# A change to a kernel

A Trainium2 kernel in raw Bass. Each change is traced through the code before it is run; then its result is given, and at the end why.

## The inputs

From the reference program:

~~~python
D_MODEL = 1024
BATCH = 1
SEQ = 256
DEPTH = 2
GRID_W = 64
CTX_LEN = 256
F32 = jnp.float32
EPS = 1e-6
HY_WIDTH = 256
POOL_WINDOWS = (2, 4, 8, 16)
POOL_WIDTH = 256
POOL_GROUP = POOL_WIDTH // len(POOL_WINDOWS)
MLA_HEADS = 8
QK_NOPE = 64
QK_ROPE = 32
V_DIM = 64
Q_LORA = 384
KV_LORA = 256
MLA_WIDTH = MLA_HEADS * V_DIM
D_MIX = HY_WIDTH + POOL_WIDTH + MLA_WIDTH
IN_WIDTH = 3 * HY_WIDTH + POOL_WIDTH + Q_LORA + KV_LORA + QK_ROPE
IN_SPLITS = (3 * HY_WIDTH,
             3 * HY_WIDTH + POOL_WIDTH,
             3 * HY_WIDTH + POOL_WIDTH + Q_LORA,
             3 * HY_WIDTH + POOL_WIDTH + Q_LORA + KV_LORA)
SM_SCALE = (QK_NOPE + QK_ROPE) ** -0.5
ROPE_THETA = 10000.0
Q_BLOCK = 128
SHORT_CONV = 3
FILT_EMB = 33
FILT_BANDS = (FILT_EMB - 1) // 2
FILT_HIDDEN = 64
DECAY_TARGET = 1e-2
FAST_DECAY_PCT = 0.3
SLOW_DECAY_PCT = 1.5
D_FF = 2816
N_EXPERTS = 8
TOP_K = 2
EXPERT_FF = 2816
N_DENSE = (DEPTH + 1) // 2
N_MOE = DEPTH // 2
~~~

The reference program's inputs, by name, type and shape:

~~~text
x: float32 [1, 256, 1024]
c: float32 [1, 1024]
ctx: float32 [1, 256, 1024]
c_ctx: float32 [1024]
norm1_g: float32 [2, 1024]
norm2_g: float32 [2, 1024]
w_ada: float32 [2, 1024, 6144]
b_ada: float32 [2, 6144]
w_in: float32 [2, 1024, 1696]
hy_short_w: float32 [2, 3, 768]
hy_short_b: float32 [2, 768]
filt_w1: float32 [2, 33, 64]
filt_b1: float32 [2, 64]
filt_freq1: float32 [2, 64]
filt_w2: float32 [2, 64, 64]
filt_b2: float32 [2, 64]
filt_freq2: float32 [2, 64]
filt_w3: float32 [2, 64, 512]
hy_bias: float32 [2, 256]
pool_w: float32 [2, 4, 64, 64]
pool_scale: float32 [2, 256]
q_norm_g: float32 [2, 384]
w_uq: float32 [2, 384, 768]
kv_norm_g: float32 [2, 256]
w_ukv: float32 [2, 256, 1024]
w_out: float32 [2, 1024, 1024]
ffn_wg: float32 [1, 1024, 2816]
ffn_wu: float32 [1, 1024, 2816]
ffn_wd: float32 [1, 2816, 1024]
moe_router: float32 [1, 1024, 8]
moe_wg: float32 [1, 8, 1024, 2816]
moe_wu: float32 [1, 8, 1024, 2816]
moe_wd: float32 [1, 8, 2816, 1024]
final_g: float32 [1024]
~~~

## The kernel

This version passes the check below. Parts that the changes do not touch are left out, as marked.

~~~python
import math
from contextlib import ExitStack
import concourse.bass as bass
import numpy as np
from concourse import mybir
F32 = mybir.dt.float32
F32R = mybir.dt.float32r
U32 = mybir.dt.uint32
I32 = mybir.dt.int32
ALU = mybir.AluOpType
ACT = mybir.ActivationFunctionType
AX = mybir.AxisListType
P = 128
D = 1024
L = 256
DEPTH = 2
KD = D // P
# ... lines 18 to 28 left out
HB = INB // 2
EPS = 1e-6
FF = 2816
NE = 8
FC = FF // 256
FH = 64
FE = 33
GRAN = 2048
RING = 3
FIRST_RING = 5
# ... lines 39 to 44 stand in the diff
TWO_PI_A = 6.28125
TWO_PI_B = 2 * math.pi - TWO_PI_A
ROUND = 1.5 * 2 ** 23
LAST = (NE, NE + 2, NE + 4, NE + 6)
KEPT = NE - 1
EMPTY = KEPT * CAP
PAR = {}
# ... lines 52 to 57 left out
def ffn_order():
    order = []
    for s in range(FC):
        order += [("gu", s, 0), ("gu", s, 1)]
        if s:
            order.append(("d", s - 1, 0))
    return order + [("d", FC - 1, 0)]
# ... lines 65 to 107 left out
def build(nc, io, table):
    with ExitStack() as ctx:
        def sb(name, shape, dt=F32):
            return ctx.enter_context(nc.sbuf_tensor(name, shape, dt))
        XT = sb("XT", [P, KD, 512])
# ... lines 113 to 134 left out
        expert_i = sb("expert_i", [1, COLS], I32)
# ... lines 136 to 145 left out
        PS = ctx.enter_context(nc.psum_tensor("PS", [P, 8, 512], F32))
        def sem(name):
            return ctx.enter_context(nc.semaphore(name))
        pe_done, act_done, dve_done = sem("pe_done"), sem("act_done"), sem("dve_done")
        raw_full = [sem(f"raw_full{i}") for i in range(FIRST_RING)]
        loaded = {"wide condition": (sem("wide_condition_loaded"), 16), "condition": (sem("condition_loaded"), 32), "start": (sem("start_loaded"), 64), "x": (sem("x_loaded"), 64), "route": (sem("route_tables_loaded"), 64),
                "stored": (sem("stored"), 32)}
        for l in range(DEPTH):
            loaded[f"hy {l}"] = (sem(f"hyena_tables_loaded{l}"), 32)
            loaded[f"pool {l}"] = (sem(f"pool_tables_loaded{l}"), 32)
            loaded[f"kv {l}"] = (sem(f"key_value_weights_loaded{l}"), 16)
# ... lines 157 to 163 stand in the diff
        x_yg, x_z = sem("x_y_gated"), sem("x_spread")
        x_first_low = sem("x_first_half_low")
        x_base, x_late, x_mean = sem("x_residual_added"), sem("x_late_added"), sem("x_first_half_mean")
        x_kept, x_weighted, x_empty = sem("x_rows_kept"), sem("x_rows_weighted"), sem("x_empty_row_zero")
# ... lines 168 to 174 stand in the diff
        def reader_of(job):
            return act_done if table["count"].get("read " + job, ("act", 1))[0] == "act" else dve_done
        def bank_of(job):
            return PS[:, table["bank"][job], :]
        def A(off, *shape):
            n = int(np.prod(shape))
            assert off + n <= NA
            v = arena[:, off:off + n]
            if len(shape) == 1:
                return v
            letters = "abcd"[:len(shape)]
            kw = {c: s for c, s in zip(letters[1:], shape[1:])}
            return v.rearrange(f"p ({' '.join(letters)}) -> p {' '.join(letters)}", **kw)
# ... lines 188 to 191 left out
        Xtok = A(0, 2, D)
# ... lines 193 to 221 left out
        crow = A(9216, 2, D)
        product = [A(0, D), A(8192, D)]
# ... lines 224 to 227 left out
        qT = A(15616, HEADS, 512)
        ropeq = A(19712, 512)
        ropek = A(20224, 2, 64)
        KT = A(0, HEADS, 512)
        V = A(4096, NT, 512)
# ... lines 233 to 242 stand in the diff
        gbf = A(7168, D)
        fdiag = A(8192, 8, P)
        rt = A(11264, 64)
        xg = A(9216, KD, 256)
        htmp = A(9216, 2, D)
        kept = A(8192, 2, D)
        back = [acc, kept]
        nothing = A(19776, 512)
        gated = A(5120, D)
# ... lines 252 to 258 left out
        def shift_row(half):
            return XT[:, 2 * half:2 * half + 2, 0:256]
        def shift_wide(k):
            return XT[:, 4 + k // 2, P * (k % 2):P * (k % 2) + P]
# ... lines 263 to 266 left out
        before = A(16512, P)
# ... lines 268 to 271 left out
        def x_raw(n):
            n = n % XRING
            if n < RING:
                return raw[:, n, :]
            return more_raw[n - RING] if n < 2 * RING else wide[:, n - 2 * RING, :]
# ... lines 277 to 279 left out
        for g, (kind, e, i) in enumerate(plan):
            n = counts.get((kind, e, i), 0)
            counts[(kind, e, i)] = n + 1
            gindex[(kind, e, i, n)] = g
        NG = len(plan)
        place, use, before_it, users = [], [], [], [[] for _ in range(FIRST_RING)]
        for g in range(NG):
            p = g % FIRST_RING if g < 2 * FIRST_RING else (g - 2 * FIRST_RING) % RING
            place.append(p)
            use.append(len(users[p]) + 1)
            before_it.append(users[p][-1] if users[p] else None)
            users[p].append(g)
        whole, slot, slot_before, in_slot, splits = [], [], [], [None] * RING, 0
        for g, (kind, l, i) in enumerate(plan):
            whole.append(kind in ("ada", "dot"))
            s = None if whole[g] else splits % RING
            slot.append(s)
            slot_before.append(None if whole[g] else in_slot[s])
            if not whole[g]:
                in_slot[s] = g
                splits += 1
# ... lines 301 to 306 stand in the diff
            return PS[:, 3 if m else (3, 2, 4, 5)[q], :].rearrange("p (k c) -> p k c", c=256)
        def kept_rows(i):
            return kept[:, i % 2, 0:CAP * 8]
        def y_part(t):
            return PS[:, 4 + t // 2, 256 * (t % 2):256 * (t % 2) + 256]
        def spread_bank(i, tt, n):
            return PS[:, (0 if tt and i in LAST else 6) + n, :]
        def ahead(g, n):
            return split_order[min(split_order.index(g) + n, len(split_order) - 1)]
        def raw_at(g):
# ... lines 317 to 329 stand in the diff
            if kind == "dot":
                return io["dot"][4 * e + i - (0 if e else 20)]
            return io[kind][e, i]
        blk = ctx.enter_context(nc.Block())
        layer_streams = {0: (0, 1), 1: (1,)}
        def attention_plan(streams):
            heads = [(s, h) for s in streams for h in range(HEADS)]
            units = [(n, j) for n, (s, h) in enumerate(heads) for j in range(1 + s)]
# ... lines 338 to 349 left out
        def _(eng):
            did = Steps(table, "pe")
            state = {"next": 0, "last": [None] * 8}
            def bank(job, b=None):
# ... lines 354 to 356 left out
                if state["last"][b]:
                    eng.wait_ge(reader_of(state["last"][b]), after("read " + state["last"][b]))
# ... lines 359 to 362 left out
            def granule(g):
                eng.wait_ge(dve_done, after(f"lo {g}"))
# ... lines 365 to 386 left out
            def turn(l, n):
# ... lines 388 to 447 left out
            def keep_busy(n, b):
                if state["last"][b]:
                    eng.wait_ge(reader_of(state["last"][b]), after("read " + state["last"][b]))
# ... lines 451 to 466 left out
            def project_in(l, streams):
                sp = span(streams)
                g = gindex[("ina", l, 0, 0)]
                hi, lo = granule(g)
# ... lines 471 to 481 left out
                for ct in range(2, 6):
                    g = gindex[("ina", l, ct // 2, 0)]
                    hi, lo = granule(g)
# ... lines 485 to 492 left out
                for b in range(2):
# ... lines 494 to 497 left out
                    for half in range(2):
                        g = gindex[("inb", l, 2 * b + half, 0)]
                        hi, lo = granule(g)
                        for t in ts:
                            if l and t < 2:
                                eng.wait_ge(dve_done, after(f"hT 1 1 {4 * half + 3} 0"))
                            for k in range(4):
                                kk, s = 4 * half + k, slice(HB * k, HB * k + HB)
# ... lines 506 to 648 left out
            def attention(l, streams):
                heads, units, first = attention_plan(streams)
# ... lines 651 to 663 left out
                def turn_p(u):
# ... lines 665 to 668 left out
                    for b in range(4):
                        at = P * b if s else 256 * (b // 2) + P * (b % 2)
# ... lines 671 to 674 left out
                def pv(pair):
                    s, h = heads[2 * pair]
                    eng.wait_ge(act_done, after(f"Vs {l}"))
                    for n in (2 * pair, 2 * pair + 1):
                        eng.wait_ge(act_done, after(f"pTs {l} {first[n] + s}"))
# ... lines 680 to 705 left out
            def gates():
                for half in range(2):
                    eng.wait_ge(act_done, after("diag"))
                    o = bank(f"gate {half}", 6 + half)
                    for j in range(4):
                        i = mm(o[:, P * j:P * j + P], ones[:, :], fdiag[:, 4 * half + j, :], start=True, stop=True)
                    i.then_inc(pe_done, 1)
                    did(f"gate {half}")
            def project_out(l, streams):
                sp = span(streams)
                for j in range(KD):
                    g = gindex[("out", l, j // 2, 0)]
                    hi, lo = granule(g)
# ... lines 719 to 732 left out
            def feed_forward():
                def gate_up(b, f):
                    fs = (0, 1) if f == 0 else (f,)
                    gs = [gindex[("ffn", 0, b + j, 0)] for j in range(len(fs))]
                    ws = [granule(g) for g in gs]
                    os = [[bank(f"gu {x} {n}", 2 * (x % 2) + n) for n in range(2)] for x in fs]
                    for k in range(KD):
                        if f == 0:
                            eng.wait_ge(dve_done, after(f"hT 0 2 {k} 1"))
                        for j, x in enumerate(fs):
                            hi, lo = ws[j]
                            for n in range(2):
                                s = slice(256 * k + P * n, 256 * k + P * n + P)
                                i = split3(os[j][n], hi[:, s], lo[:, s], hT_hi[:, k, :], hT_lo[:, k, :], k == 0, k == 7)
                            if k == KD - 1:
                                i.then_inc(pe_done, 1)
                                did(f"gu {x}", f"used {gs[j]}")
                def down(b, s):
                    g = gindex[("ffn", 0, b, 0)]
                    hi, lo = granule(g)
                    for f in range(2):
                        eng.wait_ge(dve_done, after(f"hlo {2 * s + f}"))
                    for j in range(KD):
                        o = bank(f"down {s} {j}", 4 + j % 3)
                        for f in range(2):
                            q = (2 * s + f) % 4
                            cs = slice(1024 * f + P * j, 1024 * f + P * j + P)
                            i = split3(o, hi[:, cs], lo[:, cs], h_hi[:, q, :], h_lo[:, q, :], f == 0, f == 1)
                        i.then_inc(pe_done, 1)
                        did(f"down {s} {j}", f"used {g}")
# ... lines 763 to 816 left out
            def gather(m, q):
                if q == 0:
                    eng.wait_ge(x_pick, m + 1)
                    if m >= NE // 2:
                        eng.wait_ge(x_pickTs, m - NE // 2 + 1)
                if m == 0 and q == 0:
                    eng.wait_ge(x_first_low, 2)
                if m == 0 and q == 2:
                    for tt in range(2):
                        eng.wait_ge(dve_done, after(f"xlo {tt} 1"))
                if m:
                    eng.wait_ge(x_tokens, 4 * m + q)
                o = gather_bank(m, q)
                for kk in range(2):
                    k = 2 * q + kk
                    for tt in range(2):
                        mm(o[:, kk, :], hT_hi[:, k, P * tt:P * tt + P], pick[:, tt, :], start=tt == 0, stop=False)
                        last = mm(o[:, kk, :], hT_lo[:, k, P * tt:P * tt + P], pick[:, tt, :], start=False, stop=tt == 1)
                last.then_inc(x_gather, 1)
            def turn_pick(m):
                eng.wait_ge(x_tokens, 4 * m + 4)
                eng.wait_ge(x_weights, m - NE // 2 + 2)
                if m >= NE // 2:
                    eng.wait_ge(x_late, 4 * (2 * m - NE) + 4)
                for par in range(2):
                    for tt in range(2):
                        last = mm(PS[0:CAP, 3, 256 * par + P * tt:256 * par + P * tt + P],
                                  pick[:, tt, P * par:P * par + CAP].bitcast(F32), weights_of_tokens[:, 2 * par + tt, :],
                                  start=True, stop=True)
                last.then_inc(x_pickT, 1)
            def spread(i, tts):
                eng.wait_ge(x_pickTs, (i - 1) // 2 - NE // 2 + 2)
                if i > NE:
                    eng.wait_ge(x_late, 4 * (i - NE) + 2 * tts[0])
                of = (i - 1) % 2
                for n in range(2):
                    eng.wait_ge(x_yg, 2 * (i - NE) + n + 1)
# ... lines 854 to 915 stand in the diff
                for q in range(4):
                    gather(i // 2, q)
                expert_passes(i, 2)
                last_spread(i + 2)
# ... lines 920 to 970 left out
        def _(eng):
# ... lines 972 to 974 left out
            def upto(g):
                while split["next"] <= min(g, NG - 1):
# ... lines 977 to 981 left out
                    if slot_before[n] is not None:
                        eng.wait_ge(pe_done, after(f"used {slot_before[n]}"))
# ... lines 984 to 986 left out
            def condition():
                eng.wait_ge(*loaded["condition"])
                act(csil[:, :, :], cvec[:, :, :], ACT.Silu).then_inc(act_done, 1)
# ... lines 990 to 1041 left out
            def square(l, w, streams, k):
                if w == 2:
                    eng.wait_ge(dve_done, after(f"res1 {l} {k}"))
                elif l == 1:
                    eng.wait_ge(dve_done, after(f"res2 {FC - 1} {k}"))
# ... lines 1047 to 1049 left out
                act(sq[:, k % 2, sp], XT[:, k, sp], ACT.Square).then_inc(act_done, 1)
                did(f"sq {l} {w} {k}")
            def deviation(l, w, streams):
# ... lines 1053 to 1055 left out
                act(small[:, 8 + a:8 + b], bank_of(f"ss {l} {w}")[:, a:b], ACT.Sqrt, bias=epsb[:, 0:1],
                    scale=1.0 / D).then_inc(act_done, 1)
# ... lines 1058 to 1189 left out
            def attention(l, streams):
                heads, units, first = attention_plan(streams)
# ... lines 1192 to 1245 left out
            def gates():
                for half in range(2):
                    eng.wait_ge(pe_done, after(f"gate {half}"))
                    nc.scalar.copy(gbf[:, 512 * half:512 * half + 512], bank_of(f"gate {half}")).then_inc(act_done, 1)
                    did("gb", f"read gate {half}")
# ... lines 1251 to 1253 left out
            def project_out(l, streams):
# ... lines 1255 to 1257 left out
                for k in range(KD):
# ... lines 1259 to 1265 left out
                    if l:
                        act(xg[:, k, :], XT[:, k, 256:512], ACT.Copy, scale=gsc[:, 1, 1, k, 1:2]).then_inc(act_done, 1)
# ... lines 1268 to 1280 left out
            def feed_forward():
                for b, (kind, s, half) in enumerate(order):
                    if b == 0:
                        upto(gindex[("ffn", 0, 1, 0)])
                        eng.wait_ge(*loaded["wide condition"])
                        act(crow, crow, ACT.Silu).then_inc(act_done, 1)
# ... lines 1287 to 1290 left out
                    if kind == "gu":
                        f = 2 * s + half
                        eng.wait_ge(pe_done, after(f"gu {f}"))
                        if f >= 2:
                            eng.wait_ge(dve_done, after(f"h {f - 2}"))
                        act(sgf[:, f % 2, :], bank_of(f"gu {f} 0"), ACT.Silu).then_inc(act_done, 1)
                        did(f"sg {f}", f"read gu {f} 0")
                        eng.wait_ge(dve_done, after(f"h {f}"))
                        if f >= 4:
                            eng.wait_ge(pe_done, after(f"down {f // 2 - 2} {KD - 1}"))
                        nc.scalar.copy(h_hi[:, f % 4, :], hf[:, f % 2, :]).then_inc(act_done, 1)
                        did(f"hhi {f}")
                    elif s == FC - 1:
                        root_table()
                        for k in range(KD):
                            square(1, 1, (0, 1), k)
            def gathered(m, q):
                eng.wait_ge(x_gather, 4 * m + q + 1)
                nc.scalar.copy(tokens_of(m)[:, 2 * q:2 * q + 2, :], gather_bank(m, q)).then_inc(x_tokens, 1)
            def save_pick(m):
# ... lines 1311 to 1317 stand in the diff
                nc.scalar.copy(kept_rows(i)[:, 512:768], PS[:, 5, 0:256]).then_inc(x_kept, 1)
            def weigh_first(tt):
                eng.wait_ge(rows_back, 64)
# ... lines 1321 to 1343 stand in the diff
                act(small[:, 249:250], epsb[:, 0:1], ACT.Sqrt)
                for tt in range(2):
                    for n in range(2):
                        eng.wait_ge(x_late, 4 * (i - NE) + 2 * tt + n + 1)
                        if f or tt:
# ... lines 1349 to 1353 left out
                    act(small[:, 50 + tt:51 + tt], small[:, 35 + 2 * tt:36 + 2 * tt], ACT.Sqrt, bias=small[:, 52 + tt:53 + tt],
                        scale=1.0 / D).then_inc(x_root, 1)
            def further(i):
                for q in range(4):
                    gathered(i // 2, q)
# ... lines 1359 to 1361 left out
            for l in range(DEPTH):
# ... lines 1363 to 1384 left out
                else:
# ... lines 1386 to 1396 left out
                    act(small[:, 249:250], epsb[:, 0:1], ACT.Silu).then_inc(act_done, 1)
# ... lines 1398 to 1409 left out
        def _(eng):
# ... lines 1411 to 1561 left out
            def project_in(l, streams):
# ... lines 1563 to 1569 left out
                for ct in range(6):
                    upto(ahead(gindex[("ina", l, 0, 0)], ct // 2 + 1 if ct < 5 else 4))
                    if l == 0 and ct == 0:
                        eng.wait_ge(dve_done, after(f"lo {gindex[('ina', 0, 1, 0)]}"))
# ... lines 1574 to 1717 left out
            def attention(l, streams):
                heads, units, first = attention_plan(streams)
# ... lines 1720 to 1761 left out
            def add_gated(o, l, j, k, streams, name):
                for s in streams:
                    q = slice(256 * s, 256 * s + 256)
                    v.scalar_tensor_tensor(out=XT[:, k, q], in0=o[:, q], scalar=mod[:, l, j + k, s:s + 1],
                                           in1=XT[:, k, q], op0=ALU.mult, op1=ALU.add).then_inc(dve_done, 1)
# ... lines 1767 to 1802 left out
            def feed_forward():
                for b, (kind, s, half) in enumerate(order):
                    g = gindex[("ffn", 0, b, 0)]
                    upto(ahead(g, 2 if kind == "gu" else 1))
                    if kind == "gu":
                        f = 2 * s + half
                        eng.wait_ge(act_done, after(f"sg {f}"))
                        if f >= 2:
                            eng.wait_ge(act_done, after(f"hhi {f - 2}"))
                        v.tensor_tensor(hf[:, f % 2, :], bank_of(f"gu {f} 1"), sgf[:, f % 2, :], ALU.mult).then_inc(dve_done, 1)
# ... lines 1813 to 1817 left out
                    else:
                        if s == 0:
                            eng.wait_ge(dve_done, after("dots 0 23"))
                        for k in range(KD):
                            eng.wait_ge(pe_done, after(f"down {s} {k}"))
# ... lines 1823 to 1880 left out
            def token_low(tt, half):
                eng.wait_ge(act_done, after(f"xhi {tt} {half}"))
                own = slice(4 * half, 4 * half + 4), slice(P * tt, P * tt + P)
                v.tensor_tensor(hT_lo[:, own[0], own[1]],
                                htmp[:, tt, 512 * half:512 * half + 512].rearrange("p (k c) -> p k c", c=P),
                                hT_hi[:, own[0], own[1]].bitcast(F32), ALU.subtract).then_inc(dve_done, 1)
# ... lines 1887 to 1901 left out
            def plan_passes(n):
# ... lines 1903 to 1920 left out
                if n == 2:
                    v.tensor_copy(expert_f[:, 0:NE], iota8[:, :]).then_inc(dve_done, 1)
                    did("experts of slots")
                    eng.wait_ge(dve_done, after("weights of experts"))
# ... lines 1925 to 1934 left out
                if 5 <= n < 5 + COLS - NE:
                    x = n - 5
                    if x == 0:
                        eng.wait_ge(dve_done, after(f"cum {2 * NE - 1}"))
                        eng.wait_ge(dve_done, after("experts of slots"))
# ... lines 1940 to 1955 left out
                if n == 5 + COLS - NE:
# ... lines 1957 to 1963 left out
                    v.tensor_copy(expert_i[:, :], expert_f[0:1, :]).then_inc(dve_done, 1)
# ... lines 1965 to 1995 left out
            def choose_tokens(m):
                if m >= NE // 2:
                    eng.wait_ge(x_pickT, m - NE // 2 + 1)
                elif m:
                    eng.wait_ge(x_gather, 4 * m)
                for par in range(2):
                    for tt in range(2):
                        where = place_s[:, tt, 2 * m + par:2 * m + par + 1]
                        last = v.tensor_scalar(pick[:, tt, P * par:P * par + P], iota, where, None, ALU.is_equal)
                last.then_inc(x_pick, 1)
            def weigh_tokens(m):
# ... lines 2007 to 2009 left out
                for par in range(2):
                    for tt in range(2):
                        c = 2 * m + par
                        last = v.tensor_scalar(weights_of_tokens[:, 2 * par + tt, :], ident[:, :], comb_s[:, tt, c:c + 1], None,
# ... lines 2014 to 2020 stand in the diff
                else:
                    eng.wait_ge(x_base, 6)
                for n in range(2):
                    for q in (2 * n, 2 * n + 1):
                        a, c = slice(32 * q, 32 * q + 32), slice(256 * q, 256 * q + 256)
                        for t in range(BLK):
                            last = v.tensor_tensor(gated[32 * t:32 * t + 32, c], y_part(t)[a, :], gbf[a, c], ALU.mult)
                    last.then_inc(x_yg, 1)
# ... lines 2029 to 2042 left out
            def add_late(i, tt):
                for n in range(2):
                    q = slice(512 * n, 512 * n + 512)
                    eng.wait_ge(x_z, 4 * (i - NE) + (2 * n + tt if i in LAST else 2 * tt + n) + 1)
                    if i > NE:
                        eng.wait_ge(x_late, 4 * (i - NE))
# ... lines 2049 to 2082 stand in the diff
                f = (i - NE) // 2
                for tt in range(2):
                    add_late(i, tt)
                for tt in range(2):
                    eng.wait_ge(x_sq, 4 * f + 2 * tt + 1)
                    v.tensor_scalar(small[:, 52 + tt:53 + tt], small[:, 34 + 2 * tt:35 + 2 * tt], 1.0 / D, EPS, ALU.mult,
# ... lines 2089 to 2098 left out
            for l in range(DEPTH):
# ... lines 2100 to 2115 left out
                else:
# ... lines 2117 to 2128 left out
                    more = eng.value_load(second[0:1, 0:1], min_val=0, max_val=SLOTS - NE)
# ... lines 2130 to 2136 left out
        def _(eng):
            for j in range(4):
                eng.dma_start(XT[:, 2 * j:2 * j + 2, :], io["x"][:, 2 * j:2 * j + 2, :]).then_inc(loaded["x"][0], 16)
            for g, (kind, e, i) in enumerate(plan):
                w = width(kind)
                b = before_it[g]
                if b is not None and plan[b][0] == "ada":
                    eng.wait_ge(pe_done, after(f"used {b}"))
                elif b is not None and plan[b][0] == "dot":
                    eng.wait_ge(dve_done, after(f"used {b}"))
# ... lines 2147 to 2174 stand in the diff
                    further(NE + 2)
                    with eng.If(more > 4):
                        further(NE + 4)
                        eng.wait_ge(x_out, 8)
                    eng.wait_ge(x_out, 6)
# ... lines 2180 to 2186 left out
        def _(eng):
            def load(name, *pairs):
                s = loaded[name][0]
                for dst, src in pairs:
                    eng.dma_start(dst, src).then_inc(s, 16)
# ... lines 2192 to 2196 left out
            for l in range(DEPTH):
# ... lines 2198 to 2200 left out
                if l == 0:
                    eng.wait_ge(pe_done, after(f"used {gindex[('ada', 0, 2 * BEFORE - 2, 0)]}"))
# ... lines 2203 to 2217 left out
            def token_low(tt):
                eng.wait_ge(act_done, after(f"xhi {tt} 0"))
                own = slice(P * tt, P * tt + P)
                nc.gpsimd.tensor_tensor(hT_lo[:, 0:4, own], htmp[:, tt, 0:512].rearrange("p (k c) -> p k c", c=P),
                                        hT_hi[:, 0:4, own].bitcast(F32), ALU.subtract).then_inc(x_first_low, 1)
            def row_of(n, tt):
                eng.indirect_dma_start(back[n][:, tt, :], None, io["rows"][:, :],
                                       bass.IndirectOffsetOnAxis(ap=idx8[:, 0, 2 * tt + n:2 * tt + n + 1],
                                                                 axis=0)).then_inc(rows_back, 16)
# ... lines 2227 to 2232 left out
            for i in range(1, NE):
                eng.wait_ge(x_kept, 2 * i)
# ... lines 2235 to 2240 left out
            for n in range(2):
                eng.wait_ge(rows_stored[n], 64 * ((KEPT + n) // 2))
# ... lines 2243 to 2246 left out
def lay(inputs):
    f = lambda n: np.asarray(inputs[n])
    c = np.ascontiguousarray
    io = {}
    io["x"] = c(np.concatenate([f("ctx")[0], f("x")[0]], axis=0).T.reshape(KD, P, 512).transpose(1, 0, 2))
    io["cvec"] = c(np.stack([f("c_ctx"), f("c")[0]], axis=-1).reshape(KD, P, 2).transpose(1, 0, 2))
    io["crow"] = c(np.broadcast_to(np.stack([f("c_ctx"), f("c")[0]]), (P, 2, D)))
    io["ada"] = c(f("w_ada")[:1, :, :5120].reshape(1, 2, 4, P, 10, 512).transpose(0, 4, 1, 3, 2, 5).reshape(1, 20, P, GRAN))
    dot = f("w_ada").transpose(0, 2, 1).reshape(DEPTH * 24, 2, P, D).transpose(0, 2, 1, 3).reshape(DEPTH * 24, P, GRAN)
    io["dot"] = c(dot[20:])
    w_in = f("w_in")
    io["ina"] = c(w_in[:, :, :3 * HY].reshape(DEPTH, KD, P, 3, 256).transpose(0, 3, 2, 1, 4).reshape(DEPTH, 3, P, GRAN))
    a = w_in.shape[2] - ROPE
# ... lines 2260 to 2278 stand in the diff
    for i, (kind, s, half) in enumerate(ffn_order()):
        if kind == "gu":
            both = np.stack([g5[:, :, 2 * s + half], u5[:, :, 2 * s + half]], axis=2)
            ffn[0, i] = both.transpose(1, 0, 2, 3).reshape(P, GRAN)
# ... lines 2283 to 2289 stand in the diff
        lo, hi = PAR[name]
        par[:a.shape[-1], :, lo:hi] = a.reshape(DEPTH, hi - lo, a.shape[-1]).transpose(2, 0, 1)
    for name, src in (("g1", "norm1_g"), ("g2", "norm2_g"), ("bada", "b_ada"), ("qg", "q_norm_g"), ("kvg", "kv_norm_g"),
                      ("sw", "hy_short_w"), ("sb", "hy_short_b"), ("hyb", "hy_bias"), ("psc", "pool_scale")):
        put(name, f(src).reshape(DEPTH, -1, P))
    for name, src in (("b1", "filt_b1"), ("f1", "filt_freq1"), ("b2", "filt_b2"), ("f2", "filt_freq2")):
        put(name, f(src).reshape(DEPTH, 1, FH))
    io["par"] = par
    uq = f("w_uq").reshape(DEPTH, KQ, P, HEADS, NOPE + ROPE)
    uq = np.concatenate([uq, uq[..., NOPE + ROPE // 2:], uq[..., NOPE:NOPE + ROPE // 2]], axis=-1)
    io["wuq"] = c(uq.transpose(0, 2, 1, 3, 4).reshape(DEPTH, P, KQ * HEADS * P))
    ukv = f("w_ukv").reshape(DEPTH, KKV, P, HEADS, 2, NOPE)
    io["wukv"] = c(ukv.transpose(0, 2, 1, 4, 3, 5).reshape(DEPTH, P, KKV * 1024))
# ... lines 2303 to 2321 left out
    tt = (t / (L - 1)).astype(np.float32)
# ... lines 2323 to 2335 left out
    for g, win in enumerate(WINDOWS):
        for i in range(L):
            lo, hi = max(i - win // 2, 0), min(i + win // 2, L)
# ... lines 2339 to 2363 left out
        io = {k: nc.dram_tensor(f"in_{k}", v.shape, F32, kind="ExternalInput").ap() for k, v in data.items()}
# ... lines 2365 to 2370 left out
~~~

## The check

Each version is built for the chip and then run in the instruction-level simulator with its race detector on. The run must end, and the outputs must be finite and agree with the reference within bounds. A version can fail by a data race, a semaphore race, a deadlock, NaN or inf, wrong values, a read of memory that it has not written, or a refusal by the build. The simulator fills memory that was never written with NaN and refuses most reads of bytes that still belong to an earlier tile.

## Change 1, to the kernel above

~~~diff
--- before.py
+++ after.py
@@ -39,6 +39,7 @@
 BEFORE = 4
 CAP = 96
 BLK = CAP // 32
+PARTS = (1024, 1024, 768)
 XRING = 11
 SLOTS = NE + 6
 COLS = SLOTS
@@ -157,7 +158,7 @@
             loaded[f"q {l}"] = (sem(f"query_weights_loaded{l}"), 32)
         loaded["rope keys"] = (sem("rope_keys_loaded"), 16)
         x_used = sem("x_used")
-        x_silu, x_h, x_turned = sem("x_silu"), sem("x_h"), sem("x_turned")
+        x_bank, x_silu, x_h, x_turned = sem("x_bank"), sem("x_silu"), sem("x_h"), sem("x_turned")
         x_pick, x_gather = sem("x_pick"), sem("x_gather")
         x_tokens = sem("x_tokens_saved")
         x_weights, x_pickT, x_pickTs = sem("x_weights_of_tokens"), sem("x_pickT"), sem("x_pickT_saved")
@@ -168,7 +169,6 @@
         rows_stored = [sem(f"rows_stored{n}") for n in range(2)]
         empty_stored, rows_back = sem("empty_row_stored"), sem("rows_back")
         x_sq, x_root, x_inv, x_out = sem("x_squared"), sem("x_rooted"), sem("x_inverted"), sem("x_out")
-        NGR = 3 * FC
         x_full = [sem(f"x_full{i}") for i in range(XRING)]
         def after(name):
             return table["count"].get(name, (None, 1))[1]
@@ -233,10 +233,9 @@
         qtmp = A(6144, 512)
         prob = A(7936, 4, 512)
         probT = A(9984, 4, 4, 256)
-        f_turned = A(2048, 2, BLK, 64)
         weights_of_tokens = A(3584, 4, P)
-        sg = A(4096, 2, BLK, 64)
-        hh = A(4480, BLK, 64)
+        sg = A(4096, 2, 256)
+        hh = A(4608, 2, 256)
         pickT = A(10240, 2, 256)
         squares = A(4096, D)
         acc = A(5120, 2, D)
@@ -301,6 +300,7 @@
         split_order = [g for g in range(NG) if not whole[g]]
         tokens_even = wide[:, 2 * RING - 1, :].rearrange("p (k c) -> p k c", c=256)
         tokens_odd = XT[:, 0:4, :].rearrange("p a (b c) -> p (a b) c", c=256)
+        f_turned = XT[:, 4:8, :].rearrange("p a c -> p (a c)")[:, 0:1536].rearrange("p (n t c) -> p n t c", n=2, c=256)
         def tokens_of(m):
             return tokens_odd if m % 2 else tokens_even
         def gather_bank(m, q):
@@ -317,13 +317,15 @@
             return raw[:, place[g], :] if place[g] < RING else first_raw[place[g] - RING]
         order = ffn_order()
         fpos = {x: i for i, x in enumerate(order)}
-        used_after = {}
+        stream = []
         for first, n in ((0, NE), (NE, 2), (NE + 2, 2), (NE + 4, 2)):
-            for st in range(FC * first, FC * (first + n) + 1):
-                turns = [("gu", st, 0), ("gu", st, 1)] if st < FC * (first + n) else []
-                turns += [("d", st - 1, 0)] if st > FC * first else []
-                for kind, at, half in turns:
-                    used_after[at // FC, fpos[kind, at % FC, half]] = len(used_after) + 1
+            steps = [(i, b) for i in range(first, first + n) for b in range(len(PARTS))]
+            for now, last in zip(steps + [None], [None] + steps):
+                if now:
+                    stream += [now + ("gu", k) for k in range(KD)]
+                if last:
+                    stream += [last + ("d", k) for k in range(PARTS[last[1]] // 256)]
+        used_after = {x: n + 1 for n, x in enumerate(stream)}
         def width(kind):
             return 4 * HB if kind == "inb" else GRAN
         def source(kind, e, i):
@@ -854,62 +856,76 @@
                     for tt in tts:
                         mm(spread_bank(i, tt, n), pickT[0:CAP, of, P * tt:P * tt + P],
                            gated[0:CAP, 512 * n:512 * n + 512], start=True, stop=True).then_inc(x_z, 1)
-            def expert_granule(i, j):
-                eng.wait_ge(x_full[j % XRING], 16 * (NGR // XRING * i + j // XRING + 1))
-                return x_raw(j)
-            def gate_up(i, s):
+            def expert_granule(*x):
+                n = used_after[x] - 1
+                eng.wait_ge(x_full[n % XRING], 16 * (n // XRING + 1))
+                return x_raw(n)
+            def gate_up(i, b):
                 x = tokens_of(i // 2)
-                if FC * i + s >= 2:
-                    eng.wait_ge(x_h, FC * i + s - 1)
-                if s == 0 and i in LAST:
+                n = PARTS[b] // 2
+                if b == 0 and i in LAST:
                     eng.wait_ge(x_late, 4 * (i - NE) + 4)
                     eng.wait_ge(x_sq, 2 * (i - NE) + 4)
-                if s == 0:
+                if b == 0:
                     eng.wait_ge(x_tokens, 4 * (i // 2) + 4)
-                for half in range(2):
-                    w = expert_granule(i, fpos["gu", s, half])
+                for k in range(KD):
+                    w = expert_granule(i, b, "gu", k)
                     for t in range(BLK):
+                        part = BLK * (len(PARTS) * i + b) + t
+                        if k == 0 and part >= BLK:
+                            eng.wait_ge(x_h, part - BLK + 1)
                         own = slice(P * (i % 2) + 32 * t, P * (i % 2) + 32 * t + 32)
-                        for k in range(4):
-                            for c in range(4):
-                                at = 512 * k + P * c
-                                last = mm(PS[32 * c:32 * c + 32, (FC * i + s) % 2, P * t:P * t + P], x[:, 4 * half + k, own],
-                                          w[:, at:at + P], start=half == 0 and t == 0 and k == 0,
-                                          stop=half == 1 and k == 3, skip_group_check=True)
+                        for c in range(4):
+                            last = mm(PS[32 * c:32 * c + 32, t, 0:n], x[:, k, own], w[:, n * c:n * c + n], start=k == 0,
+                                      stop=k == KD - 1)
+                        if k == KD - 1 and t < BLK - 1:
+                            last.then_inc(x_bank, 1)
+                    if k == KD - 1:
+                        last.then_inc(x_bank, 1)
+                        eng.sem_inc(x_used, 1)
+                    else:
+                        last.then_inc(x_used, 1)
+            def down(i, b):
+                part = len(PARTS) * i + b
+                f = f_turned[:, part % 2, :, :]
+                for t in range(BLK):
+                    eng.wait_ge(x_turned, BLK * part + t + 1)
+                if b == 0 and 0 < i < NE:
+                    eng.wait_ge(x_kept, 2 * i)
+                elif b == 0 and i:
+                    eng.wait_ge(x_yg, 2 * (i - NE) + 2)
+                for k in range(PARTS[b] // 256):
+                    w = expert_granule(i, b, "d", k)
+                    for kk in range(2):
+                        first = b == 0 and k == 0 and kk == 0
+                        for t in range(BLK):
+                            for q in range(4):
+                                at = 1024 * kk + 256 * q
+                                last = mm(y_part(t)[32 * q:32 * q + 32, :], f[:, t, 64 * k + 32 * kk:64 * k + 32 * kk + 32],
+                                          w[:, at:at + 256], start=first and t % 2 == 0,
+                                          stop=b == len(PARTS) - 1 and k == PARTS[b] // 256 - 1 and kk == 1,
+                                          skip_group_check=True)
                     last.then_inc(x_used, 1)
-            def down(i, s):
-                w = expert_granule(i, fpos["d", s, 0])
-                f = f_turned[:, (FC * i + s) % 2, :, :]
-                eng.wait_ge(x_turned, FC * i + s + 1)
-                if s == 0 and 0 < i < NE:
-                    eng.wait_ge(x_kept, 2 * i)
-                elif s == 0 and i:
-                    eng.wait_ge(x_yg, 2 * (i - NE) + 2)
-                for b in range(2):
-                    for t in range(BLK):
-                        for q in range(4):
-                            at = 1024 * b + 256 * q
-                            last = mm(y_part(t)[32 * q:32 * q + 32, :], f[:, t, 32 * b:32 * b + 32], w[:, at:at + 256],
-                                      start=s == 0 and b == 0 and t % 2 == 0, stop=s == FC - 1 and b == 1,
-                                      skip_group_check=True)
-                last.then_inc(x_used, 1)
             def expert_passes(first, n):
+                def beside(i, turn):
+                    if i > NE and i not in LAST and turn in (2, 4):
+                        spread(i, (turn // 4,))
+                    if i % 2 and i + 1 < NE and 1 <= turn <= 4:
+                        gather(i // 2 + 1, turn - 1)
+                    if i % 2 == 0 and turn == 3 and i + 2 >= NE:
+                        turn_pick(i // 2)
+                    if i == 0 and turn == 2:
+                        gates()
                 for i in range(first, first + n):
-                    for s in range(FC):
-                        gate_up(i, s)
-                        if s:
-                            down(i, s - 1)
+                    for b in range(len(PARTS)):
+                        gate_up(i, b)
+                        beside(i, 2 * b)
+                        if b:
+                            down(i, b - 1)
                         elif i > first:
-                            down(i - 1, FC - 1)
-                        if i > NE and i not in LAST and s in (2, 4):
-                            spread(i, (s // 4,))
-                        if i % 2 and i + 1 < NE and s in (3, 5, 7, 9):
-                            gather(i // 2 + 1, (s - 3) // 2)
-                        if i % 2 == 0 and s == 6 and i + 2 >= NE:
-                            turn_pick(i // 2)
-                        if i == 0 and s == 2:
-                            gates()
-                down(first + n - 1, FC - 1)
+                            down(i - 1, len(PARTS) - 1)
+                        beside(i, 2 * b + 1)
+                down(first + n - 1, len(PARTS) - 1)
             def last_spread(i):
                 spread(i, (0, 1))
             def further(i):
@@ -1311,7 +1327,7 @@
                 eng.wait_ge(x_pickT, m - NE // 2 + 2)
                 nc.scalar.copy(pickT[0:CAP], PS[0:CAP, 3, :].rearrange("p (a b) -> p a b", b=256)).then_inc(x_pickTs, 1)
             def keep_rows(i):
-                eng.wait_ge(x_used, used_after[i - 1, NGR - 1])
+                eng.wait_ge(x_used, used_after[i - 1, 2, "d", 2])
                 if i > 2:
                     eng.wait_ge(rows_stored[i % 2], 64 * ((i - 1) // 2))
                 nc.scalar.copy(kept_rows(i)[:, 0:512], PS[:, 4, :]).then_inc(x_kept, 1)
@@ -1321,23 +1337,27 @@
                 act(acc[:, tt, :], acc[:, tt, :], ACT.Copy, scale=small[:, 46 + tt:47 + tt]).then_inc(x_weighted, 1)
             def expert_passes(first, n):
                 for i in range(first, first + n):
-                    for s in range(FC):
-                        step = FC * i + s
-                        eng.wait_ge(x_used, used_after[i, fpos["gu", s, 1]])
-                        gate = PS[:, step % 2, 0:P * BLK].rearrange("p (t u f) -> p t u f", u=2, f=64)[:, :, 1, :]
-                        act(sg[:, step % 2, :, :], gate, ACT.Silu).then_inc(x_silu, 1)
-                        if s == 0 and first < i < NE:
+                    for b in range(len(PARTS)):
+                        w = PARTS[b] // 4
+                        for t in range(BLK):
+                            part = BLK * (len(PARTS) * i + b) + t
+                            eng.wait_ge(x_bank, part + 1)
+                            if part > 1:
+                                eng.wait_ge(x_h, part - 1)
+                            act(sg[:, part % 2, 0:w], PS[:, t, w:2 * w], ACT.Silu).then_inc(x_silu, 1)
+                        if b == 0 and first < i < NE:
                             keep_rows(i)
-                        if i % 2 and i + 1 < NE and s in (3, 5, 7, 9):
-                            gathered(i // 2 + 1, (s - 3) // 2)
-                        if i % 2 == 0 and s == 6 and i + 2 >= NE:
+                        if i % 2 and i + 1 < NE:
+                            for q in ((0,), (1, 2), (3,))[b]:
+                                gathered(i // 2 + 1, q)
+                        if i % 2 == 0 and b == 1 and i + 2 >= NE:
                             save_pick(i // 2)
-                        if i == KEPT and s == 5:
+                        if i == KEPT and b == 1:
                             weigh_first(0)
                             weigh_first(1)
-                        if i == 0 and s == 0:
+                        if i == 0 and b == 0:
                             diagonal()
-                        if i == 0 and s == 3:
+                        if i == 0 and b == 1:
                             gates()
             def last_norm(i):
                 f = (i - NE) // 2
@@ -2014,7 +2034,7 @@
                                                ALU.mult)
                 last.then_inc(x_weights, 1)
             def gate_y(i):
-                eng.wait_ge(x_used, used_after[i - 1, NGR - 1])
+                eng.wait_ge(x_used, used_after[i - 1, 2, "d", 2])
                 if i > NE:
                     eng.wait_ge(x_z, 4 * (i - NE))
                     eng.wait_ge(x_out, (i - NE) // 2 * 2 + 2 if i % 2 else i - NE)
@@ -2049,34 +2069,33 @@
                     v.tensor_tensor(Xtok[:, tt, q], spread_bank(i, tt, n), Xtok[:, tt, q], ALU.add).then_inc(x_late, 1)
             def expert_passes(first, n):
                 for i in range(first, first + n):
-                    for s in range(FC):
-                        step = FC * i + s
-                        eng.wait_ge(x_silu, step + 1)
-                        if step:
-                            eng.wait_ge(x_turned, step)
-                        up = PS[:, step % 2, 0:P * BLK].rearrange("p (t u f) -> p t u f", u=2, f=64)[:, :, 0, :]
-                        v.tensor_tensor(hh, up, sg[:, step % 2, :, :], ALU.mult).then_inc(x_h, 1)
-                        eng.wait_ge(x_h, step + 1)
-                        if step > 1:
-                            eng.wait_ge(x_used, used_after[(step - 2) // FC, fpos["d", (step - 2) % FC, 0]])
-                        v.transpose(f_turned[:, step % 2, :, :].rearrange("p t c -> p (t c)"),
-                                    hh.rearrange("p t c -> p (t c)")).then_inc(x_turned, 1)
-                        if s == 0 and i > NE and i not in LAST:
+                    for b in range(len(PARTS)):
+                        w = PARTS[b] // 4
+                        for t in range(BLK):
+                            part = BLK * (len(PARTS) * i + b) + t
+                            eng.wait_ge(x_silu, part + 1)
+                            if part > 1:
+                                eng.wait_ge(x_turned, part - 1)
+                            v.tensor_tensor(hh[:, part % 2, 0:w], PS[:, t, 0:w], sg[:, part % 2, 0:w], ALU.mult).then_inc(x_h, 1)
+                            eng.wait_ge(x_h, part + 1)
+                            v.transpose(f_turned[:, part // BLK % 2, t, 0:w], hh[:, part % 2, 0:w]).then_inc(x_turned, 1)
+                        if b == 0 and i > NE and i not in LAST:
                             gate_y(i)
-                        if s % 2 and i in (0, 2, 4):
-                            plan_passes(5 * (i // 2) + s // 2)
-                        if i > NE and i not in LAST and s in (2, 4):
-                            add_late(i, s // 4)
-                        if i % 2 and i + 1 < NE and s == 1:
+                        if i in (0, 2, 4):
+                            for x in ((0, 1), (2, 3), (4,))[b]:
+                                plan_passes(5 * (i // 2) + x)
+                        if i > NE and i not in LAST and b:
+                            add_late(i, b - 1)
+                        if i % 2 and i + 1 < NE and b == 0:
                             choose_tokens(i // 2 + 1)
-                        if i % 2 == 0 and s == 5 and i + 2 >= NE:
+                        if i % 2 == 0 and b == 0 and i + 2 >= NE:
                             weigh_tokens(i // 2)
-                        for tt in range(2):
-                            if i == KEPT and s == 6:
+                        if i == KEPT and b == 1:
+                            for tt in range(2):
                                 add_rows(tt)
-                            if i == KEPT and s == 7:
+                            for tt in range(2):
                                 add_gate(tt)
-                            if i == KEPT and s == 8:
+                            for tt in range(2):
                                 add_residual(tt)
             def last_norm(i):
                 gate_y(i)
@@ -2147,28 +2166,29 @@
                 elif b is not None:
                     eng.wait_ge(dve_done, after(f"lo {b}"))
                 eng.dma_start(raw_at(g)[:, 0:w], source(kind, e, i)).then_inc(raw_full[place[g]], 16)
-            def expert_stream(i, expert):
-                for j in range(NGR):
-                    if i or j >= XRING:
-                        at = NGR * i + j - XRING
-                        eng.wait_ge(x_used, used_after[at // NGR, at % NGR])
-                    elif j < RING:
-                        eng.wait_ge(dve_done, after(f"lo {users[j][-1]}"))
-                    elif j < 2 * RING:
+            def expert_stream(first, n, experts):
+                for at, (i, b, kind, k) in enumerate(stream):
+                    if not first <= i < first + n:
+                        continue
+                    if at >= XRING:
+                        eng.wait_ge(x_used, at - XRING + 1)
+                    elif at < RING:
+                        eng.wait_ge(dve_done, after(f"lo {users[at][-1]}"))
+                    elif at < 2 * RING:
                         eng.wait_ge(dve_done, after("projected 1"))
                     else:
-                        eng.wait_ge(pe_done, after(f"used {in_slot[(j - 2 * RING) % RING]}"))
-                    src = io["moe"][i, j] if expert is None else io["moe"][bass.ds(expert, 1), j].rearrange(
+                        eng.wait_ge(pe_done, after(f"used {in_slot[(at - 2 * RING) % RING]}"))
+                    name, j = ("moe_d", 4 * b + k) if kind == "d" else ("moe_gu", KD * b + k) if b < 2 else ("moe_last", k)
+                    src = io[name][i, j] if experts is None else io[name][bass.ds(experts[i - first], 1), j].rearrange(
                         "a p n -> (a p) n")
-                    eng.dma_start(x_raw(j), src).then_inc(x_full[j % XRING], 16)
-            for i in range(NE):
-                expert_stream(i, None)
+                    w = 2 * PARTS[b] if kind == "gu" else GRAN
+                    eng.dma_start(x_raw(at)[:, 0:w], src).then_inc(x_full[at % XRING], 16)
+            expert_stream(0, NE, None)
             eng.wait_ge(dve_done, after("plan"))
             more = eng.value_load(second[0:1, 0:1], min_val=0, max_val=SLOTS - NE)
             def further(i):
-                for n in range(i, i + 2):
-                    expert = eng.value_load(expert_i[0:1, n:n + 1], min_val=0, max_val=NE - 1)
-                    expert_stream(n, expert)
+                experts = [eng.value_load(expert_i[0:1, n:n + 1], min_val=0, max_val=NE - 1) for n in range(i, i + 2)]
+                expert_stream(i, 2, experts)
             with eng.If(more > 0):
                 further(NE)
                 with eng.If(more > 2):
@@ -2260,19 +2280,10 @@
     inb = np.concatenate([w_in[:, :, 3 * HY:], w_in[:, :, a + ROPE // 2:], w_in[:, :, a:a + ROPE // 2]], axis=2)
     io["inb"] = c(inb.reshape(DEPTH, 2, 4, P, 2, HB).transpose(0, 4, 1, 3, 2, 5).reshape(DEPTH, 4, P, 4 * HB))
     io["out"] = c(f("w_out").reshape(DEPTH, KD, P, 4, 256).transpose(0, 3, 2, 1, 4).reshape(DEPTH, 4, P, GRAN))
-    def swiglu(wg, wu, wd):
-        n = wg.shape[0]
-        out = np.empty((n, 3 * FC, P, GRAN), wg.dtype)
-        gu = out.reshape(n, 3 * FC, P, 4, 4, 2, 64)
-        g7, u7 = (w.reshape(n, 2, 4, P, FC, 4, 64) for w in (wg, wu))
-        d6 = wd.reshape(n, FC, 4, 2, 32, D)
-        for i, (kind, s, half) in enumerate(ffn_order()):
-            if kind == "gu":
-                gu[:, i, :, :, :, 0, :] = u7[:, half, :, :, s].transpose(0, 2, 1, 3, 4)
-                gu[:, i, :, :, :, 1, :] = g7[:, half, :, :, s].transpose(0, 2, 1, 3, 4)
-            else:
-                out[:, i] = d6[:, s].transpose(0, 1, 3, 2, 4).reshape(n, P, GRAN)
-        return out
+    def gate_up(at, part):
+        wg, wu = f("moe_wg")[0][:, :, at:at + part], f("moe_wu")[0][:, :, at:at + part]
+        both = np.stack([w.reshape(NE, KD, P, 4, part // 4) for w in (wu, wg)], axis=4)
+        return both.reshape(NE, KD, P, 2 * part)
     ffn = np.empty((1, 3 * FC, P, GRAN), np.float32)
     g5, u5 = (f(w)[0].reshape(KD, P, 2 * FC, P) for w in ("ffn_wg", "ffn_wu"))
     d4 = f("ffn_wd")[0].reshape(FC, 2, P, D)
@@ -2283,7 +2294,14 @@
         else:
             ffn[0, i] = d4[s].transpose(1, 0, 2).reshape(P, GRAN)
     io["ffn"] = ffn
-    io["moe"] = swiglu(f("moe_wg")[0], f("moe_wu")[0], f("moe_wd")[0])
+    io["moe_gu"] = np.concatenate([gate_up(0, PARTS[0]), gate_up(PARTS[0], PARTS[1])], axis=1)
+    io["moe_last"] = c(gate_up(PARTS[0] + PARTS[1], PARTS[2]))
+    d, at = [], 0
+    for part in PARTS:
+        w = f("moe_wd")[0][:, at:at + part].reshape(NE, 4, part // 256, 2, 32, D).transpose(0, 2, 1, 4, 3, 5)
+        d.append(w.reshape(NE, part // 256, P, GRAN))
+        at += part
+    io["moe_d"] = np.concatenate(d, axis=1)
     io["router"] = c(f("moe_router")[0].reshape(KD, P, NE).transpose(1, 0, 2))
     par = np.zeros((P, DEPTH, NPAR), np.float32)
     def put(name, a):
~~~

### Trace

1. Hunks in order.
- `PARTS = (1024, 1024, 768)`, sum 2816 = FF.
- New semaphore `x_bank`; `NGR` removed.
- `f_turned` leaves the arena; `sg` becomes 4096..4608, `hh` 4608..5120, each [2, 256].
- `f_turned` becomes the first 1536 words of `XT[:, 4:8, :]`, shape [2, 3, 256].
- `stream` and `used_after` rebuilt, 24 gu plus 11 d granules per expert.
- PE `gate_up`/`down`/`expert_passes`: PSUM banks 0..2 (one per t), banks 4, 5 for y; `x_bank`, `x_used`, `x_h`, `x_turned`; a new `eng.sem_inc(x_used, 1)`.
- ACT: Silu per part on `x_bank`; side jobs moved.
- DVE: multiply and transpose per part; the `x_used` wait before the transpose removed; side jobs moved.
- SP `expert_stream`: ring slot `at % XRING`, sources `moe_gu`, `moe_last`, `moe_d`.
- `lay`: new layouts.

2. Stream against PE order. PE issues gate_up(0,0), gate_up(0,1), down(0,0), gate_up(0,2), down(0,1), gate_up(1,0), down(0,2). The stream lists gu of `now`, then d of `last`, which is the same order. Each granule yields one `x_used` increment. `used_after[0,0,"gu",7]` = 8, `[0,1,"gu",7]` = 16, d(0,0) = 17..20, gu(0,2) = 21..28, d(0,1) = 29..32, gu(1,0) = 33..40, d(0,2) = 41..43. Slot `n % 11` and count `16*(n//11+1)` match the SP's `x_full[at % XRING]`, with global `at` across the If groups.

3. Layout. `both` per k is (c, u, part/4); n = part/2 = 512, 512, 384; `w[:, n*c:n*c+n]` holds up then gate. ACT reads `w:2w` (gate), DVE `0:w` (up). After the 32×32 block transpose, partition 32c+j, column block 2k+kk holds feature c·part/4 + 64k + 32kk + j. `moe_d` reshape (4, k, 2, 32, D) puts the same feature at partition (c, j), column 1024·kk. For part 768: 192 = 3·2·32. Index `4*b+k` runs 0..10 over 4+4+3 granules. The values line up.

4. PSUM flags. Each t has its own bank, `start=k == 0` per quadrant c, so no two groups share a bank × quadrant; 512 fp32 fills one bank exactly. `down` keeps `start` on t = 0, 2 only; t = 1 finds its columns' bits cleared in bank 4 and overwrites.

5. Banks 0..2 reuse. `gate_up` at k = 0 waits `x_h >= part - BLK + 1`; part 3 (bank 0) waits x_h ≥ 1, the multiply of part 0, which itself waited `x_silu`. ACT read, DVE read and PE overwrite are chained. Bank 2 is also `gather_bank(0, 1)`; `gate_up(0,0)` waits `x_tokens >= 4`, after its copy. For LAST, `spread_bank` uses banks 0, 1; `last_spread` follows `down` of the last part, which waited `x_turned` of all three t.

6. `sg` and `hh`. ACT part p waits `x_h >= p-1` (multiply p−2 read the slot). DVE multiply waits `x_turned >= p-1`; transpose waits `x_h >= p+1`. 4608+512 = 5120 stops at `acc`/`gated`. `squares` overlap was present at the same base.

7. Removed `x_used` wait on `f_turned`. Transpose of step s overwrites the half read by down(s−2). PE order is gate_up(s−1), down(s−2), gate_up(s); transpose ← `x_silu` ← `x_bank` on a later matmul. The Trainium skill, "PSUM — Partial Sum Buffer", states that matmuls start and complete in program order, so the engine-attached `x_bank` increment covers down(s−2). On the new home in XT[4:7]: `tokens_odd` is XT[0:4], disjoint; `xg` copies of XT in `project_out` precede; other late XT readers lie in lines left out.

8. The new `eng.sem_inc(x_used, 1)`. At k = 7 the last matmul (t = 2, c = 3) carries `x_bank`, and `x_used` is raised by a standalone semaphore operation with no wait before it. The same skill page states that sequencer-only instructions wait only for dispatch of earlier instructions, not completion, and that an increment must be attached to the producing instruction or put on a drain. Question: who relies on this count? SP: `eng.wait_ge(x_used, at - XRING + 1)` then `dma_start(x_raw(at)...)`. For at = 18 the wait is x_used ≥ 8, slot 18 % 11 = 7, the slot of gu(0,0,k=7), n = 7. Increment 8 is the `sem_inc`. No other SP wait precedes that DMA, so the write into `wide[:, 1, :]` is unordered with the 12 matmuls reading it. This repeats at at = 26 (count 16, slot 4) and in every `gate_up`.

9. The counting side of step 8. The sequencer increment can fire while the k = 6 matmuls are still in flight. Then x_used reads 7 from increments 1..6 plus the `sem_inc`, or from 1..7. The SP wait for at = 17 is x_used ≥ 7, slot 6, issued before at = 18. That wait can be met by different increments, and in one case the DMA overwrites slot 6 under the k = 6 matmuls. With a 64-deep queue and 12 matmuls per k, several earlier counts are exposed likewise. How the detector classes an unordered sequencer increment beside engine increments, the Trainium skill does not say.

10. Side jobs, deadlock. i = 0: PE `gates` at turn 2 (after gate_up(0,1)) waits "diag", done by ACT after b = 0 Silus; ACT `gates` at b = 1. Odd i: gather(q=0) at turn 1 waits `x_pick`, given by DVE at b = 0 after its three parts, whose `x_bank` is already issued; ACT `gathered` 0 follows. q = 1 at turn 2 waits `x_tokens` of q = 0; q = 2 at turn 3 waits ACT's q = 1 after b = 1 Silus; q = 3 at turn 4 likewise, ACT copies it at b = 2. `keep_rows(i)` waits d(i−1,2,2), issued after gate_up(i,0); down(i,0) waits `x_kept >= 2i` later. `turn_pick` at turn 3 follows `weigh_tokens` at b = 0. `spread` at turn 2 needs `gate_y` (b = 0); `add_late(i,0)` at b = 1, turn 4 waits x_late + 2 from it. No cycle appears.

11. KEPT: DVE `add_rows` at b = 1 leans on ACT `weigh_first` (b = 1) ← `rows_back` ← Pool ← `keep_rows(7)` at b = 0. PE is not needed in between. `plan_passes` at i = 0, b = 0 and `weigh_tokens` bodies are partly left out.

12. Weighing. Layouts, flags and waits close. The fault on every schedule is the detached `x_used` increment. It shows as an ambiguous count at the wait x_used ≥ 7 (at = 17) and as an unordered DMA overwrite of ring slot 7 (at = 18). The increment itself comes before the DMA at `at` = 18 and lacks order against the pending engine increments and the waits, so the semaphore race is expected first, with a data race on the ring close behind.

Verdict before the run: it fails with a semaphore race (chance of passing: 22 in 100).

### Result

The version failed with a semaphore race.

~~~text
SemaphoreRace: PE (I-4503) increments semaphore 123:x_used from 7 to 8 and is not ordered after SP (I-18444)'s wait for it >= 1, which can be met by PE (I-4411) (incremented it to 1) and also by this update: on hardware the wait may pass after either.
~~~

## Trying a fix

Step 8 found it: PE I-4503 is the detached `eng.sem_inc(x_used, 1)`, taking 7 to 8. SP I-18444 waits for 1 (at = 11), met by I-4411, k = 0, or early by I-4503. The k = 7 matmul must carry `x_used`; `x_bank` then counts only t = 0, 1.

~~~diff
--- before.py
+++ after.py
@@ -881,9 +881,5 @@
                         if k == KD - 1 and t < BLK - 1:
                             last.then_inc(x_bank, 1)
-                    if k == KD - 1:
-                        last.then_inc(x_bank, 1)
-                        eng.sem_inc(x_used, 1)
-                    else:
-                        last.then_inc(x_used, 1)
+                    last.then_inc(x_used, 1)
             def down(i, b):
                 part = len(PARTS) * i + b
@@ -1342,5 +1338,8 @@
                         for t in range(BLK):
                             part = BLK * (len(PARTS) * i + b) + t
-                            eng.wait_ge(x_bank, part + 1)
+                            if t < BLK - 1:
+                                eng.wait_ge(x_bank, (BLK - 1) * (len(PARTS) * i + b) + t + 1)
+                            else:
+                                eng.wait_ge(x_used, used_after[i, b, "gu", KD - 1])
                             if part > 1:
                                 eng.wait_ge(x_h, part - 1)
~~~

Every `x_used` increment now sits on a matmul, so count 8 follows the reads of slot 7. `x_bank` gives two counts per part group, and ACT takes t = 2 from `x_used` at 8, 16, 28 and onward; no wait precedes its producer. No space changes. The remaining risk is a hidden second fault, chiefly in the moved side jobs or in `f_turned` over XT, whose other readers are partly left out. Chance of passing: 77 in 100.

The patched version passed the check.

The pass confirms that with `x_used` on every granule's last matmul the checker finds no race, and that the side jobs and `f_turned` in XT raise no second fault there; the patched version was not run on a chip. The patch cures the fault and adds no wait. It gives up a uniform `x_bank`: t = 2 now leans on `used_after`. A PE wait on `x_bank` for the last matmul's count before the `sem_inc` should also order it, at the price of one more wait; this was not run.

## Why change 1 failed

On a counter that is raised by 1 each time and waited for with `wait_ge`, as `x_used` is, an increment that a wait did not count is safe only when it is ordered after the wait or after the increments that the wait counted. The Trainium skill, "PSUM — Partial Sum Buffer", gives the reason here: a sequencer-only increment waits for dispatch, not completion. Before the change each `x_used` increment was a `last.then_inc(x_used, 1)` on a matmul, and matmuls complete in program order.

A chip is exposed too (not run): count 8 can release the DMA at `at` = 18 into slot 7 while the k = 7 matmuls still read it.

The trace in hindsight. Step 8 decided it by isolating the detached `sem_inc`; step 9 gave the counting ambiguity. Step 8's "No other SP wait precedes that DMA" is false: the waits for `x_used` ≥ 1..7 at `at` = 11..17 precede it, though none covers k = 7. Step 12 placed the ambiguity "at the wait x_used ≥ 7 (at = 17)"; the message names the lowest wait, at `at` = 11. The result settles step 9's doubt about how the checker classes such an increment. The overwrite of slot 7 has the same cause and is gone from the patched version. Steps 7, 10 and 11 rested partly on left-out lines.

To carry over. When a matmul must signal two semaphores and one signal becomes a standalone `sem_inc` on PE, treat that increment as firing at dispatch and check every wait on that counter, from the lowest count up. Attach each increment of a ring-release counter to the last matmul that reads the slot, or put a wait for that matmul's completion before a standalone increment.
